# A change to a kernel

A Trainium2 kernel in Tile. Each change is traced through the code before it is run; then its result is given, and at the end why.

## The inputs

From the reference program:

~~~python
D_MODEL = 1024
BATCH = 1
SEQ = 1024
DEPTH = 1
HEAD_DIM = 64
N_HEADS_DIL = 8
N_HEADS_FOX = 8
D_DIL = N_HEADS_DIL * HEAD_DIM
D_FOX = N_HEADS_FOX * HEAD_DIM
D_MIX = D_DIL + D_FOX
D_IN = 3 * D_DIL + 3 * D_FOX + N_HEADS_FOX
DILATED_BRANCHES = ((128, 1), (512, 4), (2048, 16))
SEG = 128
BLOCK_Q = 128
N_BUCKETS = 32
MAX_DISTANCE = 2048
N_GROUPS = 4
EXPERTS_PER_GROUP = 8
N_EXPERTS = N_GROUPS * EXPERTS_PER_GROUP
TOP_K_IN_GROUP = 2
D_EXPERT = 256
EPS = 1e-6
SCALE = HEAD_DIM ** -0.5
NEG_INF = -1e30
kernel_name = "hymba_dilated_fox_hmoe_layer"
_drawn_inputs = setup_inputs
def setup_inputs(seed: int = 0) -> dict:
    key = jax.random.key(seed)
    ks = jax.random.split(key, 20)
    f32 = jnp.float32
    nrm = lambda k, shape, s: jax.random.normal(k, shape, f32) * s
    return {
        "x": nrm(ks[0], (BATCH, SEQ, D_MODEL), 1.0),
        "w_in": nrm(ks[1], (DEPTH, D_MODEL, D_IN), D_MODEL ** -0.5),
        "b_forget": 2.0 + nrm(ks[2], (DEPTH, N_HEADS_FOX), 0.5),
        "attn_norm": 1.0 + nrm(ks[3], (DEPTH, D_MODEL), 0.02),
        "out_norm_dil": 1.0 + nrm(ks[4], (DEPTH, D_DIL), 0.02),
        "out_norm_fox": 1.0 + nrm(ks[5], (DEPTH, D_FOX), 0.02),
        "w_out": nrm(ks[6], (DEPTH, D_MIX, D_MODEL), D_MIX ** -0.5),
        "ffn_norm": 1.0 + nrm(ks[7], (DEPTH, D_MODEL), 0.02),
        "w_router_group": nrm(ks[8], (DEPTH, D_MODEL, N_GROUPS), D_MODEL ** -0.5),
        "b_router_group": nrm(ks[9], (DEPTH, N_GROUPS), 0.01),
        "w_router_expert": nrm(ks[10], (DEPTH, D_MODEL, N_EXPERTS), D_MODEL ** -0.5),
        "b_router_expert": nrm(ks[11], (DEPTH, N_EXPERTS), 0.01),
        "w_expert_gate": nrm(ks[12], (DEPTH, N_EXPERTS, D_MODEL, D_EXPERT), D_MODEL ** -0.5),
        "w_expert_up": nrm(ks[13], (DEPTH, N_EXPERTS, D_MODEL, D_EXPERT), D_MODEL ** -0.5),
        "w_expert_down": nrm(ks[14], (DEPTH, N_EXPERTS, D_EXPERT, D_MODEL), D_EXPERT ** -0.5),
        "rel_bias": nrm(ks[15], (N_BUCKETS, N_HEADS_DIL), 0.5),
        "final_norm": 1.0 + nrm(ks[16], (D_MODEL,), 0.02),
    }
def setup_inputs(seed=0):
    import zlib
    import numpy as np
    out = dict(_drawn_inputs(seed))
    spreads = {}
    factors = {'out_norm_dil': 3.134,
     'out_norm_fox': 3.173,
     'ffn_norm': 2.757,
     'b_router_group': 6.914,
     'b_router_expert': 4.002,
     'final_norm': 2.867}
    for name, (base, spread) in spreads.items():
        noise = np.random.default_rng([zlib.crc32(name.encode()), seed]).standard_normal(out[name].shape)
        drawn = base * np.exp(spread * noise) if base else spread * noise
        out[name] = __import__('jax').numpy.asarray(drawn.astype(out[name].dtype))
    for name, factor in factors.items():
        out[name] = (out[name] * factor).astype(out[name].dtype)
    return out
~~~

## The kernel

This version passes the check below. Parts that the changes do not touch are left out, as marked.

~~~python
import math
from contextlib import ExitStack
import numpy as np
import concourse.bass as bass
import concourse.tile as tile
from concourse import mybir
from concourse._compat import with_exitstack
from concourse.masks import make_identity
F32 = mybir.dt.float32
F32R = mybir.dt.float32r
BF = mybir.dt.bfloat16
I32 = mybir.dt.int32
AF = mybir.ActivationFunctionType
ALU = mybir.AluOpType
AX = mybir.AxisListType
PSUM = bass.MemoryType.PSUM
DRAM = bass.MemoryType.DRAM
P = 128
T = 1024
D = 1024
NT = T // P
KT = D // P
NE = 32
FE = 256
EPS = 1e-6
NEG = -1e30
BIG = 3e38
RW = 1152
RC = 288
NR = 8
FIX1 = 1
GA = 0
KS = 1
GQ = lambda nc: nc.gpsimd
KEEP = 66
DV = 0
HS, HQ = 1, 1
EC, PL = 2, ()
LH = 0
S1 = 1
AHD = ("r2 r3", "r4 r5", "s0 r6 r7", "r8 d6", "d0 d1", "d2 d3", "r9", "d4 d5")
LATE = ("r10",)
FIX2 = 1
XF = (0, 0, 1, 1, 0, 0, 1, 2)
FSE, FSO = 25, 25
BT = 8
ORD = ((0, 1, 2, 3), (1, 2, 3, 0))
F7 = 41
NK = 3
SP = 1
OL0 = (20, 21, 22, 23)
OL1 = (20, 21, 22, 23)
LAG, LAG0 = 2, 52
AHEAD = 4
ND = 7
EV = 0
OOB = 4 * T
@with_exitstack
def hymba_layer(ctx, tc, x, w_in, b_forget, attn_norm, out_norm_dil, out_norm_fox, w_out, ffn_norm,
# ... lines 60 to 64 left out
    dram = ctx.enter_context(tc.tile_pool(name="dram", bufs=1, space=DRAM))
    const = ctx.enter_context(tc.tile_pool(name="const", bufs=1))
    bigp = ctx.enter_context(tc.tile_pool(name="bigp", bufs=4))
    ps = ctx.enter_context(tc.tile_pool(name="ps", bufs=1, space=PSUM))
    def bank(tag, bufs):
        return ps.tile([P, 512], F32, tag=tag, name=tag, bufs=bufs)
    b_s = lambda: bank("s", 3)
    b_pt = lambda: bank("pt", 2)
    b_pv = lambda: bank("pv", 1)
    b_pj = lambda: bank("pj", 2)
    R_d = dram.tile([8, RW], F32, name="R_d")
    G_d = dram.tile([8, P, RW], F32, name="G_d")
    C_d = dram.tile([8, T], F32, name="C_d")
    O_d = dram.tile([T, D], F32, name="O_d")
    XD_d = dram.tile([T, D], F32, name="XD_d")
    X2_d = dram.tile([T, D + 4], F32, name="X2_d")
    Y_d = dram.tile([2 * T, D], F32, name="Y_d")
    def bc_rows(src, n):
        return bass.AP(tensor=src.tensor, offset=src.offset, ap=[[0, P], [1, n]])
    def split(hi, lo, src, eng=None):
        ins = nc.scalar.activation(hi, src, AF.Copy)
        (eng or nc.vector).tensor_tensor(lo, src, hi, op=ALU.subtract)
        return ins
    warm = const.tile([P, 1], F32, name="warm")
    nc.vector.memset(warm, 1.0)
    nc.scalar.activation(warm, warm, AF.Sqrt)
    ident = const.tile([P, P], F32, name="ident")
    make_identity(nc, ident)
    identb = const.tile([P, P], BF, name="identb")
    nc.vector.tensor_copy(identb, ident)
    maskb = const.tile([P, P], BF, name="maskb")
    tri = const.tile([P, P], F32, name="tri")
    ones = const.tile([P, P], F32, name="ones")
    onesb = const.tile([P, P], BF, name="onesb")
    stri = const.tile([P, P], BF, name="stri")
    jp = const.tile([P, P], F32, name="jp")
    nc.gpsimd.iota(jp, pattern=[[1, P]], base=0, channel_multiplier=-1, allow_small_or_imprecise_dtypes=True)
    nc.vector.tensor_scalar(maskb, jp, 0.0, NEG, op0=ALU.is_gt, op1=ALU.mult)
    nc.vector.tensor_scalar(tri, jp, 0.0, None, op0=ALU.is_ge)
# ... lines 104 to 106 left out
    zeros = const.tile([P, P], F32, name="zeros")
    nc.vector.memset(zeros, 0.0)
    ssg = const.tile([P, 2, 4, NT], F32, name="ssg")
    rso = const.tile([P, 2, NT], F32, name="rso")
    hT = [bigp.tile([P, 4, T], F32R, tag="big", name=f"hT{i}") for i in range(4)]
    hTh = lambda kt: hT[kt // 4][:, kt % 4, :]
    hTl = lambda kt: hT[2 + kt // 4][:, kt % 4, :]
    wp = ctx.enter_context(tc.tile_pool(name="wst", bufs=1))
    raw_d, want = {}, []
    queued = []
    def hold(d, ins):
        tc.add_manual_dep(d.ins, ins.name,
                          mybir.DependencyInfo(mybir.DependencyClass.Sync, mybir.DependencyReason.DATA),
                          reason="bounded DMA backlog")
    def wload(dst, src, behind=None):
        d = nc.sync.dma_start(dst, src)
        queued.append(d.ins)
        if len(queued) > AHEAD:
            hold(d, queued[-1 - AHEAD])
        if behind is not None:
            hold(d, behind)
    NRING = 9
    def expert(i):
        q, c = divmod(i, 4)
        return 2 * q + (0, 16, 17, 1)[c]
    half = lambda tag: wp.tile([P, 2, 4, FE], F32, tag=tag, name="ring", bufs=2)
    ring = []
    def load_r(n, behind=None):
        if n >= 2 * NE:
            return
        i, h = divmod(n, 2)
        e = expert(i)
        for i, w in enumerate((w_gate, w_up)):
            wload(ring[n % NRING][:, i], w[e][h * 512:(h + 1) * 512, :].rearrange("(k p) f -> p k f", p=P), behind)
    with ExitStack() as actx:
        ap = actx.enter_context(tc.tile_pool(name="attn", bufs=1))
        gain = wp.tile([P, D], F32, tag="q2", name="gain", bufs=2)
        xpair = []
        def load_x(t):
            if t % 2 == 0:
                xpair.append(wp.tile([P, 2, D], F32, tag="q1", name="xt", bufs=2))
            xt = xpair[-1][:, t % 2]
            nc.sync.dma_start(xt, x[t * P:(t + 1) * P, :])
            return xt
        def norm_in(t, xt):
            sq = ap.tile([P, D], F32, tag="on", name="sq", bufs=1)
            ss = ap.tile([P, 1], F32, tag="nm", name="ss", bufs=8)
            nc.scalar.activation(sq, xt, AF.Square, accum_out=ss)
            rs = ap.tile([P, 1], F32, tag="nm", name="rs", bufs=8)
# ... lines 156 to 158 left out
            h = ap.tile([P, D], F32, tag="prob", name="h", bufs=4)
            nc.vector.scalar_tensor_tensor(h, xt, rs, gain, op0=ALU.mult, op1=ALU.mult)
            for g in range(2):
                tp = b_pt()
                for j in range(4):
                    kt = 4 * g + j
                    nc.tensor.transpose(tp[:, j * P:(j + 1) * P], h[:, kt * P:(kt + 1) * P], ident)
                tk = slice(t * P, (t + 1) * P)
                split(hT[g][:, :, tk], hT[2 + g][:, :, tk], tp.rearrange("p (k c) -> p k c", c=P))
        def bias_table():
            rb = ap.tile([P, P], F32, tag="pth", name="rb", bufs=3)
# ... lines 170 to 172 left out
            at = ap.tile([4, P], F32, tag="pth", name="at", bufs=3)
            nc.gpsimd.iota(at, pattern=[[1, P]], base=0, channel_multiplier=-32, allow_small_or_imprecise_dtypes=True)
            rn = ap.tile([4, P], F32, tag="pth", name="rn", bufs=3)
            nc.vector.tensor_scalar(rn, at, 0.0, NEG, op0=ALU.is_ge, op1=ALU.mult)
            nc.vector.scalar_tensor_tensor(rn, at, 8.0, rn, op0=ALU.is_lt, op1=ALU.mult)
            oh = ap.tile([P, 3, RC], F32, tag="prob", name="oh", bufs=4)
            nc.sync.dma_start(oh, onehot[0:P])
            on = ap.tile([4, 3, RC], F32, tag="prob", name="on", bufs=4)
            nc.sync.dma_start(on, onehot[P:P + 4])
            L = wp.tile([P, 3, RC], F32, tag="q1", name="L", bufs=2)
            M = ap.tile([P, RC], F32, tag="on", name="M", bufs=1)
            for d in range(3):
                bk = b_s()
                nc.tensor.matmul(bk[:, :RC], rb, oh[:, d, :], start=True, stop=False)
                nc.tensor.matmul(bk[:, :RC], rn, on[:, d, :], start=False, stop=True)
# ... lines 188 to 198 left out
        def load_w(c0, cn, kts=KT, k0=0, spare=False, eng=None, extra=0):
            raw = wp.tile([P, kts, cn + extra], F32, tag="wraw", name="wraw", bufs=2)
            rows = w_in[k0 * P:(k0 + kts) * P].rearrange("(k p) c -> p k c", p=P)
            nc.sync.dma_start(raw[:, :, 0:cn], rows[:, :, c0:c0 + cn])
            if extra:
                nc.sync.dma_start(raw[:, :, cn:], rows[:, :, 3072:3080])
                cn += extra
            if spare:
                hi = ap.tile([P, kts, cn], F32R, tag="bias", name="whi", bufs=2)
                lo = ap.tile([P, kts, cn], F32R, tag="bias", name="wlo", bufs=2)
            else:
                hl = wp.tile([P, 2, kts, cn], F32R, tag="whl", name="whl", bufs=2)
# ... lines 211 to 213 left out
        lf = ap.tile([P, 8, NT], F32, name="lf")
        bfb = ap.tile([P, 8], F32, name="bfb")
        nc.sync.dma_start(bfb, bc_rows(b_forget, 8))
        def forget_sum():
            tmp = ap.tile([P, 8, NT], F32, name="ftmp")
# ... lines 219 to 225 left out
            lfa = ap.tile([P, 8, NT], F32, name="lfa")
# ... lines 227 to 232 left out
            nct = ap.tile([64, P], F32, tag="prob", name="nct", bufs=4)
            nc.vector.tensor_scalar(nct, bk[:64, :P], -1.0, None, op0=ALU.mult)
            nc.sync.dma_start(C_d.rearrange("h (t j) -> (h t) j", j=P), nct)
        def load_v(quad):
            c0 = (1024 if quad < 2 else 2560) + (quad % 2) * 256
            return [load_w(c0, 256, 4, k0, extra=0 if quad else 8) for k0 in (0, 4)]
# ... lines 239 to 253 left out
        def new_v():
            return ap.tile([P, NT, 4, P], F32R, tag="vq", name="vq")
        def q_cols(pair):
            fox, j = divmod(pair, 4)
            return fox * 1536 + j * P
        def proj_qk(pair, wq=None):
            qb = q_cols(pair)
            both = [wp.tile([P, 2, T], F32R, tag=n, name=n, bufs=2) for n in ("q1", "q2", "k2")]
# ... lines 262 to 285 left out
        def load_bias(pair, hd):
            fox, j = divmod(pair, 4)
            h = 2 * j + hd
            bias = ap.tile([P, T], F32, tag="bias", name="bias", bufs=2)
            if fox:
                nc.sync.dma_start(bias, bass.AP(tensor=C_d.tensor, offset=C_d.offset + h * T, ap=[[0, P], [1, T]]))
            else:
                nc.sync.dma_start(G_d[h], bass.AP(tensor=R_d.tensor, offset=R_d.offset + h * RW, ap=[[0, P], [1, RW]]))
                nc.sync.dma_start(bias, bass.AP(tensor=G_d.tensor, offset=G_d.offset + h * P * RW + 127,
                                                ap=[[RW - 1, P], [1, T]]))
            return bias
        def scores(pr, fox, qk, bias, den, hd, st):
            q1, q2, k2 = qk
            for qq in range(2):
# ... lines 300 to 302 left out
                pt_ = ap.tile([P, T], F32, tag="prob", name="prob", bufs=4)
                nm = None
                for c0, n in ([(0, 384), (384, 256)] if qi == 4 else [(c, min(512, nk - c)) for c in range(0, nk, 512)]):
# ... lines 306 to 313 left out
                    nm2 = ap.tile([P, 1], F32, tag="nm", name="nm", bufs=8)
# ... lines 315 to 324 left out
        def values(pr, vq, vh, oT, hd, st):
            def trans_q(jj, qq, tp):
                diag = jj == st
                for kk in range(2):
                    kb = 2 * jj + kk
                    if diag and kk == 1:
                        if qq == 0:
                            continue
                        o = 256
                    else:
                        o = kk * 256 + qq * P
                    nc.tensor.transpose(tp[:, o:o + P], pr[qq][:, kb * P:(kb + 1) * P], ident)
            def trans(jj, tp=None):
                diag = jj == st
                if tp is None:
                    tp = b_pt()
                    trans_q(jj, 0, tp)
                trans_q(jj, 1, tp)
                n = 384 if diag else 512
                pth = ap.tile([P, 512], F32R, tag="pth", name="pth", bufs=3)
                ptl = ap.tile([P, 512], F32R, tag="ptl", name="ptl", bufs=3)
                split(pth[:, :n], ptl[:, :n], tp[:, :n])
                return pth, ptl
# ... lines 348 to 371 left out
            ol = ap.tile([64, 256], F32, tag="ol", name="ol", bufs=2)
            nc.scalar.activation(ol, pv[64:128, :256], AF.Copy)
            nc.vector.tensor_tensor(oT[hd * 64:hd * 64 + 64, st * 256:(st + 1) * 256], pv[0:64, :256], ol, op=ALU.add)
        def finish_pair(pair, oT, den):
            rden = ap.tile([P, NT, 2], F32, tag="rden", name="rden", bufs=2)
            nc.vector.reciprocal(rden, den)
            on = ap.tile([P, NT, 2, 64], F32, tag="on", name="on", bufs=1)
# ... lines 379 to 390 left out
            for t in range(NT):
                sc = ap.tile([P, P], F32, tag="sc", name="sc", bufs=2)
# ... lines 393 to 403 left out
        def load_wo(half):
            for k in range(4):
                if half == 0 and k < 2:
                    if k == 0:
                        raws = wp.tile([P, 2, D], F32, tag="whl", name="woraw2", bufs=2)
                    raw = raws[:, k]
                else:
                    raw = wp.tile([P, D], F32, tag="wraw", name="woraw", bufs=2)
# ... lines 412 to 416 left out
        def out_dil():
            load_wo(0)
            nxt = None
            xts_ = [wp.tile([P, 2, D], F32, tag=tag, name="xtd", bufs=2) for tag in ("q2", "k2")]
            ohl = wp.tile([P, 2, 2, 512], F32R, tag="q1", name="odhl", bufs=2)
            for t in range(NT + 1):
                cur = nxt
                if t < NT:
                    rows = slice(t * P, (t + 1) * P)
                    ot = wp.tile([P, 512], F32, tag="wraw", name="otd", bufs=2)
# ... lines 427 to 469 left out
        for i, _ in enumerate(g0):
# ... lines 471 to 473 left out
        gT = const.tile([P, KT], F32, name="gT")
        nc.sync.dma_start(gT, ffn_norm.rearrange("o (k p) -> p (o k)", p=P))
        gO = const.tile([P, 2, 4], F32, name="gO")
# ... lines 477 to 479 left out
        first, last = ORD[0][0], ORD[1][3]
# ... lines 481 to 483 left out
        def run_fill(upto):
            nonlocal fdone
            while fill is not None and fdone < upto:
                fdone += 1
                next(fill, None)
        def values_of(u, pr):
            p, hd, st = u
            if st == first and hd == 0:
                oTs[p] = ap.tile([P, T], F32, tag="oT", name="oT", bufs=1)
            yield from values(pr, vqs[p // 2], (p % 2) * 2 + hd, oTs[p], hd, st)
            if st == last and hd == 1:
                squares.append(finish_pair(p, oTs[p], dens[p]))
                next(squares[-1])
        nfill, fsteps, steps = 0, 1, 0
        pend = None
        squares = []
        for u in units + [None]:
            sc = iter(())
            if u is not None:
                p, hd, st = u
                if hd == 0 and st == first:
                    run_fill(999)
                    dens[p] = ap.tile([P, NT, 2], F32, tag="den", name="den", bufs=2)
                    fill, fdone, steps = None, 0, 0
                    if p == 7:
                        wo = [bigp.tile([P, 4, D], F32R, tag="big", name=f"wo{i}") for i in range(4)]
# ... lines 510 to 514 left out
                next(sc)
            if pend is not None:
                xf = XF[4 * pend[0][1] + pend[0][2]]
                if xf:
# ... lines 519 to 528 left out
            pend = (u, pr)
            if u is not None and hd == 1 and st == 1:
                nc.sync.dma_start(Y_d[p * 256:(p + 1) * 256, :].rearrange("(q r) (b c) -> q (r b) c", r=2, c=P),
                                  zeros[:, None, :].to_broadcast([P, 16, P]))
            if u is not None and p == 7 and hd == 0 and st == ORD[0][1]:
                for n, tag in enumerate(("whl", "whl")):
                    ring.append(half(tag))
                    load_r(n)
            if u is not None and hd == 0 and st == first:
                if p // 2 not in vqs:
                    wv = load_v(p // 2)
                    vqs[p // 2] = new_v()
# ... lines 541 to 553 left out
    mw = ctx.enter_context(tc.tile_pool(name="mw", bufs=1))
    rdp = ctx.enter_context(tc.tile_pool(name="rdp", bufs=1))
    def row(name, i):
        pool, tag = ((mw, "row"), (wp, "wraw"))[i % 2]
        return pool.tile([P, D + 4], F32, tag=tag, name=name, bufs=2)
    big_pair = lambda name: bigp.tile([P, 2, 2, 4, FE], F32, tag="big", name=name)
    big_gw = lambda name: bigp.tile([P, 2, 2, 2, 512], F32R, tag="big", name=name)
    pairA = big_pair("rpairA")
    gws = [big_gw("gw0")]
    rdx_ = bigp.tile([P, 2, 2, D], F32, tag="big", name="rdx")
    rdx = [rdx_[:, i] for i in range(2)]
    gws.append(big_gw("gw1"))
    q2a, q1a = half("q2"), half("q1")
    ring += [half("q2"), half("k2"), q1a, q2a, half("k2"), half("q1")]
    ring.append(pairA[:, 0])
    rdx.append(pairA[:, 1].rearrange("p i k f -> p (i k f)").rearrange("p (k d) -> p k d", k=2))
    def load_d(e, behind=None):
        if e % ND < 4:
            rd = rdp.tile([P, 2, D], F32, tag="rd", name="rd", bufs=4)
        else:
            rd = rdx[e % ND - 4]
        wload(rd, w_down[expert(e)].rearrange("(k p) f -> p k f", p=P), behind)
        raw_d[e] = rd
    def split_quarter(raw, m, eng=None):
        w, q = gws[m // 2 % 2][:, m % 2], m % 2
        src = raw[:, :, 2 * q:2 * q + 2, :].rearrange("p i k f -> p k i f")
        hi, lo = (w[:, i].rearrange("p k (i f) -> p k i f", f=FE) for i in range(2))
        split(hi, lo, src, eng)
    def split_half(n, eng=None, load=True):
        if n < 2 * NE:
            for q in range(2):
                split_quarter(ring[n % NRING], 2 * n + q, (nc.gpsimd, None)[q] if eng == 'mix' else eng)
            if n and load:
                want.append(n + NRING)
                while len(want) > (LAG if n >= LAG0 else 0):
                    load_r(want.pop(0))
    def gather(xg, src_ix):
        return nc.gpsimd.indirect_dma_start(out=xg, out_offset=None, in_=X2_d[:, :],
                                     in_offset=bass.IndirectOffsetOnAxis(ap=src_ix, axis=0),
                                     bounds_check=T - 1, oob_is_err=False)
    def trans_x(xg):
        tps = []
        for g in range(2):
            tp = b_pt()
            for j in range(4):
                kt = 4 * g + j
                nc.tensor.transpose(tp[:, j * P:(j + 1) * P], xg[:, kt * P:(kt + 1) * P], ident)
            tps.append(tp)
        return tps
    def evac_x(tp, j, g):
        side = j % 3 == 1
        xt = [x_[g][:, :, 0::3] if side else x_[g][:, :, 1:3] for x_ in (xh, xl)]
        src = lambda k: tp[:, k * P:(k + 1) * P].rearrange("p (b c) -> p b c", b=2)
        for k in range(4):
            nc.scalar.activation(xt[0][:, k], src(k), AF.Copy, scale=gT[:, 4 * g + k:4 * g + k + 1])
        for k in range(4):
            nc.vector.scalar_tensor_tensor(xt[1][:, k], src(k), gT[:, 4 * g + k:4 * g + k + 1], xt[0][:, k].bitcast(F32),
                                           op0=ALU.mult, op1=ALU.subtract)
    def after(*ins):
        st = ExitStack()
        for i in ins:
            st.enter_context(tc.issue_after(i))
        return st
    dstM = const.tile([P, 3, 8], I32, name="dstM")
    srcM = const.tile([P, 3, 8], I32, name="srcM")
    srcF = const.tile([P, 3, 2], I32, name="srcF")
    srcF0 = const.tile([P, 2], I32, name="srcF0")
    eqA = const.tile([P, 2, 8], F32, name="eqA")
    L = mw.tile([P, NT, 40], F32, name="Lg")
    mx = mw.tile([P, NT, 2, 8], F32, name="mx")
    with tc.tile_pool(name="p4", bufs=1) as p4:
        rraw = rdp.tile([P, KT, 40], F32, tag="rd", name="rraw", bufs=4)
# ... lines 626 to 629 left out
        wr = p4.tile([P, KT, 80], F32R, name="wr")
# ... lines 631 to 635 left out
        br = p4.tile([P, 40], F32, name="br")
# ... lines 637 to 639 left out
        io = const.tile([P, P], F32, name="io")
        nc.gpsimd.iota(io, pattern=[[1, P]], base=0, channel_multiplier=0, allow_small_or_imprecise_dtypes=True)
        dst1 = p4.tile([P, NT, 2], F32, name="dst1")
        nc.gpsimd.iota(dst1, pattern=[[2 * P, NT], [1, 2]], base=-OOB, channel_multiplier=2,
                       allow_small_or_imprecise_dtypes=True)
        table = b_pv()
        acc = const.tile([P, NT + 1, NE], BF, name="acc")
        nc.vector.memset(acc[:, 0, :], 0.0)
        sgn = p4.tile([P, NE], F32, name="sgn")
        nc.vector.memset(sgn, 1.0)
        for down_ in (slice(1, 16, 2), slice(16, 32, 2)):
            nc.vector.memset(acc[0:1, 0, down_], 1.0 - P)
            nc.vector.memset(sgn[:, down_], -1.0)
        tm = p4.tile([P, 2, 8], F32, name="tm")
        nc.vector.memset(tm, 0.0)
        E_k = const.tile([P, NT, 2], F32, name="E_k")
        POS = const.tile([P, NT, 2], F32, name="POS")
        VALS = const.tile([P, NT, 2, 2], F32R, name="VALS")
        rs2 = p4.tile([P, NT], F32, name="rs2")
        rms2 = p4.tile([P, NT], F32, name="rms2")
        def load_o(g):
            ot = rdp.tile([P, 4, 512], F32, tag="rd", name="ot", bufs=4)
            nc.sync.dma_start(ot, O_d[g * 512:(g + 1) * 512, 512:].rearrange("(t p) c -> p t c", p=P))
            return [ot[:, t] for t in range(4)]
        def norm_o(t, ot):
            nc.scalar.activation(ot, ot, AF.Copy, scale=rso[:, 1, t:t + 1])
            oh_ = p4.tile([P, 512], F32R, tag="oTh", name="oTh", bufs=2)
            ol_ = p4.tile([P, 512], F32R, tag="oTl", name="oTl", bufs=2)
            tp = b_pt()
            for j in range(4):
                nc.tensor.transpose(tp[:, j * P:(j + 1) * P], ot[:, j * P:(j + 1) * P], ident)
            split(oh_, ol_, tp)
            return oh_, ol_
        def load_xd(t):
            xt = row("x4", t)
            nc.sync.dma_start(xt[:, 0:D], XD_d[t * P:(t + 1) * P, :])
            return xt
        hi_done = {}
        def out_proj(t, o, x2):
            rows = slice(t * P, (t + 1) * P)
            oh_, ol_ = o
            ss = p4.tile([P, 2], F32, tag="ss", name="ss", bufs=2)
            for n in range(2):
                c = slice(n * 512, (n + 1) * 512)
                bk = b_s()
                for k in range(4):
                    ks = slice(k * P, (k + 1) * P)
                    nc.tensor.matmul(bk, oh_[:, ks], wo[2][:, k, c], start=(k == 0), stop=False)
                    nc.tensor.matmul(bk, oh_[:, ks], wo[3][:, k, c], start=False, stop=False)
# ... lines 689 to 705 left out
        def router(t, x2):
            hs = []
            for g in range(2):
# ... lines 709 to 712 left out
                hx = p4.tile([P, 4, 2, P], F32R, tag="h2", name="h2", bufs=2)
# ... lines 714 to 722 left out
            ls = p4.tile([80, 256], F32, tag="ls", name="ls", bufs=1)
# ... lines 724 to 730 left out
        V = nc.vector
        V.tensor_copy(VALS, dst1[:, :, :, None].to_broadcast([P, NT, 2, 2]))
        meta = p4.tile([P, NT, 4], F32, name="meta")
        V.memset(meta, 0.0)
        def gates():
            Q = GQ(nc)
            tl = lambda shape, name: p4.tile([P] + shape, F32, name=name)
# ... lines 738 to 758 left out
        def route(t):
            tl = lambda shape, name, dt=F32: p4.tile([P] + shape, dt, tag=name, name=name, bufs=1 if name in ("pm", "Os", "sel4") else 2)
# ... lines 761 to 778 left out
            O = tl([2, NE], "Ohot")
# ... lines 780 to 796 left out
            for k in range(2):
                po = p4.tile([P, P], F32R, tag=f"po{k}", name=f"po{k}", bufs=1)
# ... lines 799 to 802 left out
        def route_last():
            a, n = NT - 2, 2
            spare = p4.tile([P, 512], F32R, tag="oTl", name="rspare", bufs=2)
# ... lines 806 to 816 left out
            rhs = p4.tile([P, 512], F32R, tag="oTh", name="rlast", bufs=2)[:, 0:n * 2 * NE].rearrange(
# ... lines 818 to 829 left out
            O = spare[:, 0:n * 2 * NE].bitcast(F32).rearrange("p (t k e) -> p t k e", t=n, k=2)
            V.tensor_tensor(O, io[:, None, None, 0:NE].to_broadcast([P, n, 2, NE]),
                            ek[:, :, :, None].to_broadcast([P, n, 2, NE]), op=ALU.is_equal)
            Ab = p4.tile([P, n, NE], BF, name="Abl")
# ... lines 834 to 847 left out
            for i in range(n):
                for k in range(2):
                    po = p4.tile([P, P], F32R, tag=f"po{k}", name=f"po{k}", bufs=1)
# ... lines 851 to 856 left out
        def keep(n):
            for _ in range(n):
                nc.tensor.matmul(idle[:, 0:(NT - 2) * NE], onesb, acc[:, 0:NT - 2, :].rearrange("p t e -> p (t e)"),
                                 start=True, stop=True)
# ... lines 861 to 914 left out
        LO, HI, ALL = slice(0, 64), slice(64, P), slice(0, P)
        V.tensor_scalar(eqA, tab[:, 0], 0.0, None, op0=ALU.is_equal)
        V.tensor_tensor(tm[HI, 0], eqA[HI, 0], tab[LO, 1, 0], op=ALU.mult)
        off0 = p4.tile([P, 2], I32, name="off0")
# ... lines 919 to 930 left out
    def load_y():
        yys = []
        for i in range(NT // 2):
            yy = bigp.tile([P, 2, 2, D], F32, tag="big", name="fy")
            for k in range(2):
                t = 2 * i + k
                nc.sync.dma_start(yy[:, k], Y_d[2 * t * P:2 * (t + 1) * P, :].rearrange("(p k) c -> p k c", k=2))
                yys.append(yy[:, k])
        return yys
    early = {}
    def combine_kept(t, bks, ks):
        for n, bk in enumerate(bks):
            for i in ks:
                for q in range(2):
                    nc.tensor.matmul(bk, hots[i // 2][:, i % 2, t], kept[i][:, q, n * 512:(n + 1) * 512],
                                     start=False, stop=(i == NK - 1 and q == 1), skip_group_check=True)
    def second_rows(t, yy):
        bks = [(b_pt, b_pj, b_s)[t % 3]() for _ in range(2)]
        for n, bk in enumerate(bks):
            if t == 0:
                nc.tensor.matmul(bk, hots[0][:, 0, t], kept[0][:, 0, n * 512:(n + 1) * 512], start=True, stop=True)
            nc.scalar.activation(bk, yy[:, 1, n * 512:(n + 1) * 512], AF.Copy)
        return bks
    def final(yys, combine):
        if not combine:
            for yy in yys:
                nc.gpsimd.tensor_tensor(yy[:, 0, :], yy[:, 0, :], yy[:, 1, :], op=ALU.add)
        def finish_out(t):
            o, ss = yys[t][:, 0, :], sss[t]
            nc.vector.reciprocal(ss, ss)
            halves = [slice(0, D)] if t < NT - 1 else [slice(0, 512), slice(512, D)]
            for c in halves:
                (nc.gpsimd if t in PL and combine else nc.vector).scalar_tensor_tensor(
                    o[:, c], o[:, c], ss, gain_l[:, c], op0=ALU.mult, op1=ALU.mult)
                nc.sync.dma_start(out[t * P:(t + 1) * P, c], o[:, c])
        sss = []
        for t, yy in enumerate(yys):
            o = yy[:, 0, :]
            if combine:
                combine_kept(t, early[t], range(NK - 1 if t < EC else 0, NK))
                if t + 2 < NT:
                    early[t + 2] = second_rows(t + 2, yys[t + 2])
                for n, bk in enumerate(early.pop(t)):
                    c = slice(n * 512, (n + 1) * 512)
                    nc.vector.tensor_tensor(o[:, c], o[:, c], bk, op=ALU.add)
            if t:
                finish_out(t - 1)
            ss = mo.tile([P, 1], F32, tag="fss", name="fss", bufs=3)
            if t < NT - 1:
                nc.scalar.activation(yy[:, 1, :], o, AF.Square, accum_out=ss)
            else:
                s2 = [mo.tile([P, 1], F32, tag="gate", name="fs2", bufs=2) for _ in range(2)]
                for n in range(2):
                    c = slice(n * 512, (n + 1) * 512)
                    nc.scalar.activation(yy[:, 1, c], o[:, c], AF.Square, accum_out=s2[n])
                nc.vector.tensor_tensor(ss, s2[0], s2[1], op=ALU.add)
            nc.scalar.activation(ss, ss, AF.Sqrt, scale=1.0 / D, bias=epsT)
            sss.append(ss)
        finish_out(NT - 1)
    mo = ctx.enter_context(tc.tile_pool(name="mo", bufs=1))
    xh, xl = ([mo.tile([P, 4, 4, 64], F32R, name=f"{n}{g}") for g in range(2)] for n in ("xh", "xl"))
    def gate_up(gu, c0, h):
        for k in range(4):
            kt = 4 * h + k
            wh, wl = (gws[h][:, k // 2, i, k % 2] for i in range(2))
            ah, al = (a[h][:, k].rearrange("p b c -> p (b c)")[:, c0:c0 + P] for a in (xh, xl))
            nc.tensor.matmul(gu, ah, wh, start=(kt == 0), stop=False)
            nc.tensor.matmul(gu, ah, wl, start=False, stop=False)
            nc.tensor.matmul(gu, al, wh, start=False, stop=(kt == KT - 1))
    def gate_cols(parts):
        gs = mo.tile([P, 2], F32, tag="gate", name="gate", bufs=2)
        for to, xg, rows, first, mask in parts:
            g = gs[to]
            nc.scalar.activation(g[:, 0:1], xg[rows, D:D + 1], AF.Copy, scale=1.0 if mask is None else mask[rows])
            nc.vector.tensor_scalar(g[:, 1:2], xg[rows, D + 2:D + 3], first[rows], xg[rows, D + 1:D + 2],
                                    op0=ALU.mult, op1=ALU.add)
        return gs
    def act_mul(gu, gs):
        sg = mo.tile([P, FE], F32, tag="sg", name="sg", bufs=1)
        nc.scalar.activation(sg, gu[:, 0:256], AF.Silu, scale=gs[:, 0:1])
        nc.vector.scalar_tensor_tensor(sg, sg, gs[:, 1:2], gu[:, 256:512], op0=ALU.mult, op1=ALU.mult)
        return sg
    def trans_h(hm):
        tp = b_pv()
        for j in range(2):
            nc.tensor.transpose(tp[:, j * P:(j + 1) * P], hm[:, j * P:(j + 1) * P], ident)
        ht = mo.tile([P, 256], F32, tag="ht", name="ht", bufs=1)
        nc.scalar.activation(ht, tp[:, :256], AF.Copy)
        return ht
    def down(ht, rd, parts):
        bks = []
        for n in range(2):
            bks.append(b_s())
            for j in range(2):
                nc.tensor.matmul(bks[n], ht[:, j * P:(j + 1) * P], rd[:, j, n * 512:(n + 1) * 512],
                                 start=(j == 0), stop=(j == 1))
        for of, xg, rows, w in parts:
            for n in range(2):
                y = xg[rows, n * 512:(n + 1) * 512]
                if w is None:
                    nc.vector.tensor_tensor(y, y, bks[n][of], op=ALU.add)
                else:
                    nc.vector.scalar_tensor_tensor(y, y, w[rows], bks[n][of], op0=ALU.mult, op1=ALU.add)
    def scatter(y, dst_ix):
        return nc.gpsimd.indirect_dma_start(out=Y_d[:, :], out_offset=bass.IndirectOffsetOnAxis(ap=dst_ix, axis=0),
                                     in_=y, in_offset=None, bounds_check=2 * T - 1, oob_is_err=False)
    def overflow_list():
# ... lines 1038 to 1042 left out
        lim = mo.tile([NE, 7], F32, name="lim")
        nc.gpsimd.iota(lim, pattern=[[P, 7]], base=P, channel_multiplier=0, allow_small_or_imprecise_dtypes=True)
        more = mo.tile([NE, 7], F32, name="more")
        nc.vector.tensor_tensor(more, cb[:NE, 0:7], lim, op=ALU.is_gt)
        ov = mo.tile([NE, 1], F32, name="ov")
        nc.vector.tensor_reduce(ov, more, axis=AX.X, op=ALU.add)
        desc = mo.tile([NE, 1], F32, name="desc")
        nc.vector.tensor_scalar(desc, cb[:NE, NO:NO + 1], 0.0, None, op0=ALU.is_gt)
        cm = mo.tile([NE, NO], BF, name="cm")
# ... lines 1052 to 1054 left out
        shb = mo.tile([NE, NE], BF, name="shb")
# ... lines 1056 to 1060 left out
        conf = mo.tile([NE, 1], F32, name="conf")
        nc.vector.tensor_scalar(conf, pc[:NE, 0:1], 1.5 * P, None, op0=ALU.is_gt)
        nc.vector.tensor_tensor(ov, ov, conf, op=ALU.add)
        ovb = mo.tile([NE, NO], BF, name="ovb")
# ... lines 1065 to 1069 left out
        stt = mo.tile([NE, 1], F32, name="stt")
        nc.vector.tensor_copy(stt, sb_[:NE, 0:1])
        en = mo.tile([NE, 1], F32, name="en")
# ... lines 1073 to 1075 left out
        ind = mo.tile([NE, NO], BF, name="ind")
        nc.vector.scalar_tensor_tensor(ind, io[:NE, 0:NO], en, i1, op0=ALU.is_lt, op1=ALU.mult)
        vals = mo.tile([NE, 4, P], BF, tag="ht", name="vals", bufs=1)
        nc.gpsimd.iota(vals[:, 0, :], pattern=[[0, P]], base=0, channel_multiplier=1, allow_small_or_imprecise_dtypes=True)
        nc.vector.tensor_copy(vals[:, 1, :], stt.to_broadcast([NE, P]))
        nc.vector.tensor_copy(vals[:, 2, :], conf.to_broadcast([NE, P]))
        nc.vector.tensor_copy(vals[:, 3, :], desc.to_broadcast([NE, P]))
        yield None
        lb_ = b_pj()
        rows = [vals[:, 0, :], vals[:, 1, :], onesb[:NE], vals[:, 2, :], vals[:, 3, :]]
        for i, v in enumerate(rows):
            nc.tensor.matmul(lb_[:, i * NO:(i + 1) * NO], v, ind, start=True, stop=True)
        yield None
        lst = ones[:, 0:5 * NO].rearrange("p (i r) -> p i r", r=NO)
        nc.vector.tensor_copy(lst, lb_[:, 0:5 * NO].rearrange("p (i r) -> p i r", r=NO))
        nov = mo.tile([P, 1], F32, name="nov")
        nc.vector.tensor_reduce(nov, lst[:, 2, :], axis=AX.X, op=ALU.add)
        novi = mo.tile([P, 1], I32, name="novi")
        nc.vector.tensor_copy(novi, nov)
        rr = mo.tile([P, 1], F32, name="rr")
        nc.vector.memset(rr, 0.0)
        over.extend((lst, novi, rr))
    RI = (0, 2, 1)
    def gsrc(j):
        if j < 5 and j % 3 == 0:
            return srcF0[:, j // 3:j // 3 + 1]
        return (srcF if j < 5 else srcM)[:, RI[j % 3], j // 3:j // 3 + 1]
    hts = {}
    xgs = [row(f"xg{i}", i) for i in range(4)] + [mo.tile([P, D + 4], F32, name="xg4")]
    NX = len(xgs)
    gd = [gather(xgs[j], gsrc(j)) for j in range(NX)]
    for i, op in enumerate(LATE):
        (load_r if op[0] == "r" else load_d)(int(op[1:]), gd[GA].ins if i >= LH else None)
    for g, tp in enumerate(trans_x(xgs[0])):
        evac_x(tp, 0, g)
    par = mo.tile([P, 3, 8], I32, name="par")
    nc.vector.tensor_scalar(par, dstM, 1, None, op0=ALU.bitwise_and)
    firstM = mo.tile([P, 3, 8], F32, name="firstM")
    nc.vector.tensor_scalar(firstM, par, 0, None, op0=ALU.is_equal)
    mkA = mo.tile([P, 2, 8], F32, name="mkA")
    nc.vector.tensor_scalar(mkA, eqA, -1.0, 1.0, op0=ALU.mult, op1=ALU.add)
    fA1 = mo.tile([P, 8], F32, name="fA1")
    nc.vector.tensor_copy(fA1, firstM[:, 1])
    nc.vector.memset(fA1[0:64], 1.0)
    epsT = mo.tile([P, 1], F32, name="epsT")
    nc.vector.memset(epsT, EPS)
    tok0 = mo.tile([P, NT], F32, name="tok0")
    nc.gpsimd.iota(tok0, pattern=[[P, NT]], base=0, channel_multiplier=0, allow_small_or_imprecise_dtypes=True)
    srcL = mo.tile([P, NK], F32, name="srcL")
    rel = mo.tile([P, NK, NT], F32, name="rel")
    kept, hots, over = [], [], []
    NO = 24
    nob = mo.tile([P, NO], BF, name="nob")
    nc.vector.memset(nob, -1.0)
    hms = {}
    ET = mybir.EngineType
    with tc.manual_schedule(engines={ET.PE, ET.Pool, ET.Activation, ET.DVE}):
        def job(i):
            q, c = divmod(i, 4)
            x0, xq, x1 = (xgs[(3 * q + k) % NX] for k in range(3))
            f0, f1, fq = (firstM[:, k, q:q + 1] for k in range(3))
            m0, m1 = (mkA[:, k, q:q + 1] for k in range(2))
            e0, e1 = (eqA[:, k, q:q + 1] for k in range(2))
            return ((((ALL, x0, ALL, f0, m0),), ((ALL, x0, ALL, f0),), 64),
                    (((LO, x0, HI, f0, e0), (HI, xq, HI, fq, None)), ((LO, x0, HI, None), (HI, xq, HI, fq)), 128),
                    (((LO, xq, LO, fq, None), (HI, x1, LO, f1, e1)), ((LO, xq, LO, fq), (HI, x1, LO, f1)), 0),
                    (((ALL, x1, ALL, f1, m1),), ((ALL, x1, ALL, fA1[:, q:q + 1]),), 64))[c]
        def finish(i, ht):
            q, c = divmod(i, 4)
            j = 3 * q + c - 1
            if c and 0 < j < 3 * 8 - 4:
                gather(xgs[(j + 4) % NX], gsrc(j + 4))
            down(ht, raw_d.pop(i), job(i)[1])
            if c:
                y = xgs[j % NX][:, 0:D]
                if j < 3 * 7:
                    sc = scatter(y, dstM[:, RI[c - 1], q:q + 1])
                    if j >= 3 * 7 - HS:
                        hold(sc, queued[-HQ])
                else:
                    if i == NE - 2:
                        hts[0] = trans_h(hms.pop(NE - 1))
                    yk = wp.tile([P, 2, D], F32R, tag=("q1", "k2", "q1")[c - 1], name="yk", bufs=2)
                    for n in range(2):
                        cc = slice(n * 512, (n + 1) * 512)
                        split(yk[:, 0, cc], yk[:, 1, cc], y[:, cc])
                    kept.append(yk)
            if i + ND < NE:
                load_d(i + ND)
        def token_onehot(i):
            if i % 2 == 0:
                hots.append(wp.tile([P, 2, NT, P], F32R, tag=("k2", "q2")[i // 2], name="oh", bufs=2))
            nc.vector.tensor_tensor(hots[i // 2][:, i % 2], io[:, None, :].to_broadcast([P, NT, P]),
                                    rel[:, i, :, None].to_broadcast([P, NT, P]), op=ALU.is_equal)
        for e in range(NE):
# ... lines 1171 to 1176 left out
            gu = b_pj()
            cols, _, c0 = job(e)
            gs = gate_cols(cols)
            gate_up(gu, c0, 0)
            split_half(2 * e + 2)
            if e == NE - 1:
                finish(e - 2, ht)
            if e:
                ht = trans_h(hms.pop(e - 1))
            tps = None
            if e % 4 != 2 and e + 1 < NE:
                j = 3 * ((e + 1) // 4) + (e + 1) % 4
                tps = trans_x(xgs[j % NX])
                evac_x(tps[0], j, 0)
            if e in OL0:
                next(ol_steps, None)
            gate_up(gu, c0, 1)
            if tps and EV == 0:
                evac_x(tps[1], j, 1)
            hms[e] = act_mul(gu, gs)
            if tps and EV == 1:
                evac_x(tps[1], j, 1)
            if SP == 0:
                split_half(2 * e + 3)
            if e in OL1:
                next(ol_steps, None)
            if 0 < e < NE - 2:
                finish(e - 1, ht)
            if tps and EV == 2:
                evac_x(tps[1], j, 1)
            if NE - 1 - NK <= e < NE - 1:
                token_onehot(e - (NE - 1 - NK))
            if SP == 1:
                split_half(2 * e + 3)
        finish(NE - 2, ht)
        yys = load_y()
        for t in range(EC):
            early[t] = second_rows(t, yys[t])
            combine_kept(t, early[t], (0,))
        finish(NE - 1, hts[0])
        for t in range(EC):
            combine_kept(t, early[t], (1,))
        gain_l = rdp.tile([P, D], F32, tag="rd", name="gain_l", bufs=4)
# ... lines 1220 to 1224 left out
    with tc.For_i(0, n_over, 1):
# ... lines 1226 to 1233 left out
        es = mo.tile([P, 5], F32, name="es")
        nc.vector.tensor_reduce(es, s16, axis=AX.X, op=ALU.add)
        off = mo.tile([P, 1], F32, name="off")
        nc.vector.tensor_tensor(off, rr, es[:, 1:2], op=ALU.subtract)
        nc.vector.tensor_tensor(off, off, es[:, 3:4], op=ALU.subtract)
        nc.vector.tensor_scalar(off, off, float(P), float(P), op0=ALU.mult, op1=ALU.add)
        ei = mo.tile([P, 1], I32, name="ei")
# ... lines 1241 to 1243 left out
        for h in range(2):
            r = half("q2")
            for i, w in enumerate((w_gate, w_up)):
                nc.sync.dma_start(r[:, i], w[bass.ds(e_reg, 1), h * 512:(h + 1) * 512, :]
                                  .rearrange("o (k p) f -> p (o k) f", p=P))
            for q in range(2):
                split_quarter(r, 2 * h + q)
        ovd = rdp.tile([P, 2, D], F32, tag="rd", name="ovd", bufs=4)
        nc.sync.dma_start(ovd, w_down[bass.ds(e_reg, 1)].rearrange("o (k p) f -> p (o k) f", p=P))
        pq = tri[:, 32:48].rearrange("p (t k) -> p t k", k=2)
        pc = mo.tile([P, 2], F32, name="pc")
# ... lines 1255 to 1262 left out
        for g in range(2):
            po = rdp.tile([P, 8, P], F32R, tag="rd", name="po2", bufs=4)
# ... lines 1265 to 1267 left out
            for i in range(8):
                nc.tensor.matmul(tb2[:, 0:2], po[:, i], VALS[:, g * 4 + i // 2, i % 2, :],
                                 start=(g + i == 0), stop=(g == 1 and i == 7))
        t2 = mo.tile([P, 1], F32, name="t2")
        nc.vector.tensor_copy(t2, tb2[:, 0:1])
        d2 = mo.tile([P, 1], I32, name="d2")
        nc.vector.tensor_scalar(d2, t2, float(OOB), None, op0=ALU.add)
        c2 = mo.tile([P, 1], I32, name="c2")
        c2b = mo.tile([P, 1], I32, name="c2b")
        nc.vector.tensor_scalar(c2, d2, 1, None, op0=ALU.logical_shift_right)
        f2 = mo.tile([P, 1], F32, name="f2")
        nc.vector.tensor_scalar(c2b, d2, 1, None, op0=ALU.bitwise_and)
        nc.vector.tensor_scalar(f2, c2b, 0, None, op0=ALU.is_equal)
        gather(xgs[0], c2)
        for g, tp in enumerate(trans_x(xgs[0])):
            evac_x(tp, 0, g)
        gu = b_pj()
# ... lines 1285 to 1305 left out
_INS = ["x", "w_in", "b_forget", "attn_norm", "out_norm_dil", "out_norm_fox", "w_out", "ffn_norm",
        "w_router_group", "b_router_group", "w_router_expert", "b_router_expert",
        "w_expert_gate", "w_expert_up", "w_expert_down", "rel_bias", "final_norm"]
def kernel(**inputs):
# ... lines 1310 to 1313 left out
    for name in _INS:
        a = np.ascontiguousarray(inputs[name])
        arrays[f"in_{name}"] = a
        args.append(nc.dram_tensor(f"in_{name}", a.shape, mybir.dt.from_np(a.dtype), kind="ExternalInput").ap())
    oh = _bias_onehot()
    arrays["bias_onehot"] = oh
    args.append(nc.dram_tensor("bias_onehot", oh.shape, F32, kind="ExternalInput").ap())
    args.append(nc.dram_tensor("out_0", (1, T, D), F32, kind="ExternalOutput").ap())
# ... lines 1322 to 1326 left out
~~~

## The check

Each version is built for the chip and then run in the instruction-level simulator with its race detector on. The run must end, and the outputs must be finite and agree with the reference within bounds. A version can fail by a data race, a semaphore race, a deadlock, NaN or inf, wrong values, a read of memory that it has not written, or a refusal by the build. The simulator fills memory that was never written with NaN and refuses most reads of bytes that still belong to an earlier tile. Tile gives a tile its slot at its first write; tiles of one tag take their slots in the order in which the code first writes them, while other ready work may be reordered; a deadlock over slots is found when the kernel is built.

## Change 1, to the kernel above

~~~diff
--- before.py
+++ after.py
@@ -38,8 +38,8 @@
 EC, PL = 2, ()
 LH = 0
 S1 = 1
-AHD = ("r2 r3", "r4 r5", "s0 r6 r7", "r8 d6", "d0 d1", "d2 d3", "r9", "d4 d5")
-LATE = ("r10",)
+AHD = ("r2 r3", "r4 r5", "s0 r6 r7", "r8", "d0 d1", "d2 d3", "", "d4 d5")
+LATE = ("r9",)
 FIX2 = 1
 XF = (0, 0, 1, 1, 0, 0, 1, 2)
 FSE, FSO = 25, 25
@@ -52,7 +52,7 @@
 OL1 = (20, 21, 22, 23)
 LAG, LAG0 = 2, 52
 AHEAD = 4
-ND = 7
+ND = 6
 EV = 0
 OOB = 4 * T
 @with_exitstack
@@ -125,7 +125,7 @@
             hold(d, queued[-1 - AHEAD])
         if behind is not None:
             hold(d, behind)
-    NRING = 9
+    NRING = 8
     def expert(i):
         q, c = divmod(i, 4)
         return 2 * q + (0, 16, 17, 1)[c]
@@ -556,17 +556,15 @@
     def row(name, i):
         pool, tag = ((mw, "row"), (wp, "wraw"))[i % 2]
         return pool.tile([P, D + 4], F32, tag=tag, name=name, bufs=2)
-    big_pair = lambda name: bigp.tile([P, 2, 2, 4, FE], F32, tag="big", name=name)
     big_gw = lambda name: bigp.tile([P, 2, 2, 2, 512], F32R, tag="big", name=name)
-    pairA = big_pair("rpairA")
+    dhl = bigp.tile([P, 2, 2, D], F32R, tag="big", name="dhl")
     gws = [big_gw("gw0")]
     rdx_ = bigp.tile([P, 2, 2, D], F32, tag="big", name="rdx")
     rdx = [rdx_[:, i] for i in range(2)]
     gws.append(big_gw("gw1"))
     q2a, q1a = half("q2"), half("q1")
-    ring += [half("q2"), half("k2"), q1a, q2a, half("k2"), half("q1")]
-    ring.append(pairA[:, 0])
-    rdx.append(pairA[:, 1].rearrange("p i k f -> p (i k f)").rearrange("p (k d) -> p k d", k=2))
+    ring += [half("k2"), half("q2"), q1a, q2a, half("k2"), half("q1")]
+    dhi, dlo = (dhl[:, i] for i in range(2))
     def load_d(e, behind=None):
         if e % ND < 4:
             rd = rdp.tile([P, 2, D], F32, tag="rd", name="rd", bufs=4)
@@ -619,7 +617,7 @@
     srcF = const.tile([P, 3, 2], I32, name="srcF")
     srcF0 = const.tile([P, 2], I32, name="srcF0")
     eqA = const.tile([P, 2, 8], F32, name="eqA")
-    L = mw.tile([P, NT, 40], F32, name="Lg")
+    L = mw.tile([P, NT, 40], F32, tag="Lg", name="Lg", bufs=1)
     mx = mw.tile([P, NT, 2, 8], F32, name="mx")
     with tc.tile_pool(name="p4", bufs=1) as p4:
         rraw = rdp.tile([P, KT, 40], F32, tag="rd", name="rraw", bufs=4)
@@ -1010,20 +1008,47 @@
         nc.scalar.activation(sg, gu[:, 0:256], AF.Silu, scale=gs[:, 0:1])
         nc.vector.scalar_tensor_tensor(sg, sg, gs[:, 1:2], gu[:, 256:512], op0=ALU.mult, op1=ALU.mult)
         return sg
-    def trans_h(hm):
+    def trans_h(hm, in_three=False):
         tp = b_pv()
         for j in range(2):
             nc.tensor.transpose(tp[:, j * P:(j + 1) * P], hm[:, j * P:(j + 1) * P], ident)
+        if in_three:
+            hh = mo.tile([P, 256], F32R, tag="ht", name="hh", bufs=1)
+            hl = mw.tile([P, NT, 40], F32R, tag="Lg", name="hl", bufs=1).rearrange("p t e -> p (t e)")[:, 0:256]
+            split(hh, hl, tp[:, :256])
+            return hh, hl
         ht = mo.tile([P, 256], F32, tag="ht", name="ht", bufs=1)
         nc.scalar.activation(ht, tp[:, :256], AF.Copy)
         return ht
+    def down_split(rd, j):
+        split(dhi[:, j], dlo[:, j], rd[:, j])
+    def residual(parts):
+        (_, xg, rows, w), = parts
+        bks = [b_s() for _ in range(2)]
+        for n, bk in enumerate(bks):
+            nc.scalar.activation(bk, xg[rows, n * 512:(n + 1) * 512], AF.Copy, scale=w)
+        return bks
+    def project(ht, rd, bks=None):
+        first, bks = bks is None, bks or [b_s() for _ in range(2)]
+        for n, bk in enumerate(bks):
+            c = slice(n * 512, (n + 1) * 512)
+            for j in range(2):
+                js = slice(j * P, (j + 1) * P)
+                if isinstance(ht, tuple):
+                    trio = ((ht[0], dhi[:, j, c]), (ht[0], dlo[:, j, c]), (ht[1], dhi[:, j, c]))
+                else:
+                    trio = ((ht, rd[:, j, c]),)
+                for i, (a, w) in enumerate(trio):
+                    nc.tensor.matmul(bk, a[:, js], w, start=first and j + i == 0,
+                                     stop=(j == 1 and i == len(trio) - 1), skip_group_check=not first)
+        return bks
+    def evict(bks, parts):
+        (_, xg, rows, _), = parts
+        for n, bk in enumerate(bks):
+            nc.scalar.activation(xg[rows, n * 512:(n + 1) * 512], bk, AF.Copy)
     def down(ht, rd, parts):
-        bks = []
-        for n in range(2):
-            bks.append(b_s())
-            for j in range(2):
-                nc.tensor.matmul(bks[n], ht[:, j * P:(j + 1) * P], rd[:, j, n * 512:(n + 1) * 512],
-                                 start=(j == 0), stop=(j == 1))
+        add(project(ht, rd), parts)
+    def add(bks, parts):
         for of, xg, rows, w in parts:
             for n in range(2):
                 y = xg[rows, n * 512:(n + 1) * 512]
@@ -1140,12 +1165,23 @@
                     (((LO, x0, HI, f0, e0), (HI, xq, HI, fq, None)), ((LO, x0, HI, None), (HI, xq, HI, fq)), 128),
                     (((LO, xq, LO, fq, None), (HI, x1, LO, f1, e1)), ((LO, xq, LO, fq), (HI, x1, LO, f1)), 0),
                     (((ALL, x1, ALL, f1, m1),), ((ALL, x1, ALL, fA1[:, q:q + 1]),), 64))[c]
+        through_psum = lambda i: i % 4 in (0, 3) and i < NE - 1
+        in_three = lambda i: i % 4 == 0
         def finish(i, ht):
+            finish_b(i, finish_a(i, ht))
+        def finish_a(i, ht, bks=None):
             q, c = divmod(i, 4)
             j = 3 * q + c - 1
             if c and 0 < j < 3 * 8 - 4:
                 gather(xgs[(j + 4) % NX], gsrc(j + 4))
-            down(ht, raw_d.pop(i), job(i)[1])
+            return project(ht, raw_d.pop(i), bks)
+        def finish_b(i, bks):
+            q, c = divmod(i, 4)
+            j = 3 * q + c - 1
+            if through_psum(i):
+                evict(bks, job(i)[1])
+            else:
+                add(bks, job(i)[1])
             if c:
                 y = xgs[j % NX][:, 0:D]
                 if j < 3 * 7:
@@ -1177,17 +1213,25 @@
             gu = b_pj()
             cols, _, c0 = job(e)
             gs = gate_cols(cols)
+            base = None
+            if in_three(e):
+                down_split(raw_d[e], 0)
+            elif e and in_three(e - 1):
+                down_split(raw_d[e - 1], 1)
+                base = residual(job(e - 1)[1])
             gate_up(gu, c0, 0)
             split_half(2 * e + 2)
             if e == NE - 1:
                 finish(e - 2, ht)
             if e:
-                ht = trans_h(hms.pop(e - 1))
+                ht = trans_h(hms.pop(e - 1), in_three(e - 1))
             tps = None
             if e % 4 != 2 and e + 1 < NE:
                 j = 3 * ((e + 1) // 4) + (e + 1) % 4
                 tps = trans_x(xgs[j % NX])
                 evac_x(tps[0], j, 0)
+            if e and e % 4 == 0:
+                base = residual(job(e - 1)[1])
             if e in OL0:
                 next(ol_steps, None)
             gate_up(gu, c0, 1)
@@ -1200,14 +1244,20 @@
                 split_half(2 * e + 3)
             if e in OL1:
                 next(ol_steps, None)
+            bks = None
             if 0 < e < NE - 2:
-                finish(e - 1, ht)
+                bks = finish_a(e - 1, ht, base)
+                if not through_psum(e - 1):
+                    finish_b(e - 1, bks)
+                    bks = None
             if tps and EV == 2:
                 evac_x(tps[1], j, 1)
             if NE - 1 - NK <= e < NE - 1:
                 token_onehot(e - (NE - 1 - NK))
             if SP == 1:
                 split_half(2 * e + 3)
+            if bks:
+                finish_b(e - 1, bks)
         finish(NE - 2, ht)
         yys = load_y()
         for t in range(EC):
~~~

### Trace

1. Hunks in order.
   - `AHD` loses `d6` and `r9`, and one entry becomes "". `LATE` becomes `r9`.
   - `ND` goes 7→6 and `NRING` 9→8.
   - `pairA` (tag "big") gives way to `dhl` [P,2,2,D] F32R, 16 KiB. `rdx` keeps two halves. The ring order starts k2, q2.
   - `L` gets tag "Lg", shared with the new `hl`.
   - `trans_h` gains a split form, and `down_split`, `residual`, `project`, `evict` and `add` are new; they touch tags "ht" and "Lg", PSUM "s", and `dhl`.
   - `finish` is split into `finish_a` and `finish_b`, and the loop places them, the residual seed and the weight splits.

2. Does the ring have eight entries, each free before its reload? `ring` is whl, whl, k2, q2, q1a, q2a, k2, q1, which is eight. r8 goes to index 0, after `s0` in `AHD`. r9 goes to index 1, as r10 did with nine entries. Then `split_half(2)` queues 10 into index 2, just read. A middle trip, n=30, loads 38 into index 6, just read. With `LAG` 2, n=52 and 53 hold 60 and 61, n=54 issues 60, and n=57 issues 63. `load_r` drops n ≥ 64. r63 is issued at e=27 and split at e=30. No half is skipped.

3. Down weights: `e % ND < 4` takes tag "rd", and remainders 4 and 5 take `rdx[0]` and `rdx[1]`. d0 to d5 are still in `AHD`. `finish_b(0)` loads d6 after the matmuls on d0, and `finish_b(25)` loads d31. `down_split(raw_d[e], 0)` at e=4 finds d4. At e=8, d8 was loaded by `finish_b(2)` at e=3. At e=28, d28 came from `finish_b(22)`. The pop happens in `finish_a(e-1)`, later than `down_split(raw_d[e - 1], 1)`. Every key exists.

4. Do the tail tiles find slots under the manual engine order? `token_onehot(0)` at e=28 wants k2. Index 2 was last read by `split_half(58)`, earlier in e=28, so the swap of k2 and q2 serves this. Hots at e=30 want q2: index 3 ended at n=59. The yk of job 29 wants q1: index 4 ended at n=60. The yk of job 30 wants the other k2: index 6 ended at n=62. The yk of job 31 wants q1: index 7 ended at n=63, in e=30. None waits on later work.

5. "big" has four slots. The first writes run gw0 (`s0`), rdx (d4), gw1, then `dhl` at e=0, behind the four `wo` tiles. `dhl` is last read by job 28 at e=29, before `load_y`. Job 31's weights have 31 % 6 = 1, so they lie in "rd" and not in a slot `load_y` needs. Space does not grow: `dhl` matches `pairA`, and `hl` has L's shape.

6. `hl` takes L's slot at e=1. The printed loop and tail never read `L`. Its readers (`route`, `route_last`, `gates`) are partly left out, but all run inside p4, before the expert loop. `hh` uses "ht" at 1 KiB, as `ht` does.

7. Operands: `split(hh, hl, tp[:, :256])` has one PSUM input on ScalarE, then PSUM minus SBUF on VectorE, so a single tensor input comes from PSUM. `dhi` and `dlo` are written in both j before `project` at e+1. The trio multiplies F32R by F32R with 512 columns. The product leaves out only lo·lo, which is small. Legal.

8. Residual arithmetic: job c=0 has `(ALL, x0, ALL, f0)` and c=3 has `(ALL, x1, ALL, fA1)`, so the single-part unpacking fits. y·w seeded and then added to equals the old `scalar_tensor_tensor`. Is y final when it is read? For job 3 at e=4, job 2's add into x1[LO] ran in `finish_b(2)` at e=3. Job 0's x0 is untouched before e=1. Between seed and `evict`, `finish_a(3)` gathers into `xgs[6 % 5]` = 1, while x1 is index 2. `finish_a(5)` at e=6 gathers into index 2, after job 3's scatter at e=4. The gather of job 2 (j=1) fills index 0, scattered at job 1. The data order holds.

9. Bank occupancy: `residual` holds two of three "s" banks from early in e=1 to the end of e=1. Job 1 at e=2 needs the third and the first, and the first is freed by `evict`. At e=4 and e=5, two jobs in succession seed. Job 3's `evict` closes e=4 before the seed of e=5. ScalarE writes the seed, PE accumulates, ScalarE evicts, and no later instruction is needed by an earlier one.

10. Could the shared "ht" with `vals` now deadlock? `vals` waits for PE's `project`. That needs `ht` (ScalarE, earlier), `rd` (loaded earlier) and "s" banks freed by `evict` (ScalarE, earlier), so nothing stands behind the stalled writes. The next `trans_h` waits for the matmul on `vals`. PE reaches that through `trans_x`, whose pt banks were evacuated in an earlier trip. It holds.

11. Does start=False add onto a ScalarE seed? By the Trainium skill's PSUM page, ScalarE writes leave `has_written` alone, and a matmul without `first_mm` adds only where the bit is set. A previous 512-column group on 128 partitions sets all of them. In steady state, the "s" users are `project` groups 512 wide, with bits set. At e=4 the banks were last covered by jobs 1 and 2 or by the accumulation of job 0, which sets bits too. Closed for the printed loop.

12. At e=1 the seeded banks come from p4. `out_proj` is printed with full 512-column groups in `b_s()`. The bank of `idle`, written 192 columns wide, and the banks in `router`, `route`, `route_last` and `overflow_list` are left out. A narrow start=True group last in a seeded bank would drop the residual there. The printed overflow bank is `b_pj`. No printed line puts a narrow group there.

13. `AHD`'s empty entry is parsed in left-out lines. Job 27's `hold(sc, queued[-HQ])` names r63's load, issued at e=27, whose slot was freed at e=26. Jobs 29 to 31 are not seeded: job 31 has `i < NE - 1` false and uses `add`. `trans_h(hms.pop(NE - 1))` still follows job 30's matmuls.

14. Weighing: slots, order, operands and arithmetic close. The riskiest new access is job 0's accumulation at e=1 onto `residual`'s seed. The printed `nc.tensor.matmul(bk, oh_[:, ks], wo[2][:, k, c], start=(k == 0), stop=False)` covers it, unless a left-out narrow group intervenes. If it fails, finite wrong values would come first. The forecast is a pass.

Verdict before the run: it passes the check (chance of passing: 66 in 100).

### Result

The version passed the check. It also gave the right result on a Trainium2 chip.

## Why change 1 passed

A near version deadlocked:

~~~text
DeadlockException: Deadlock detected!
Tile gain_l_10662 (needed by I-10663, InstDMACopy from kernel.py::1274) is waiting for a slot of tag 'rd' of pool 'rdp' (bufs=4); all of that tag's slots are held by rd_10058, rd_10153, rd_9853, rd_9958.
Tile oh_10387 (needed by I-10388, InstTensorTensor from kernel.py::1207) is waiting for a slot of tag 'k2' of pool 'wst' (bufs=2); all of that tag's slots are held by ring_6650, ring_6651.
Tile fy_10614 (needed by I-10615, InstDMACopy from kernel.py::937) is waiting for a slot of tag 'big' of pool 'bigp' (bufs=4); all of that tag's slots are held by fy_10611, gw0_6644, gw1_6646, rpairA_6643.
[cut]
~~~

From that version to this one (the hunks that bear on the fault; 7 others are left out):

~~~diff
--- before.py
+++ after.py
@@ -565,7 +564,6 @@
     gws.append(big_gw("gw1"))
     q2a, q1a = half("q2"), half("q1")
-    ring += [half("q2"), half("k2"), q1a, q2a, half("k2"), half("q1")]
-    dhi = pairA[:, 0].rearrange("p i k f -> p (i k f)").rearrange("p (k d) -> p k d", k=2).bitcast(F32R)
-    rdx.append(pairA[:, 1].rearrange("p i k f -> p (i k f)").rearrange("p (k d) -> p k d", k=2))
+    ring += [half("k2"), half("q2"), q1a, q2a, half("k2"), half("q1")]
+    dhi, dlo = (dhl[:, i] for i in range(2))
     def load_d(e, behind=None):
         if e % ND < 4:
~~~

The tightest place is the slot for the first token one-hot tile. `token_onehot(0)` runs at e=28 with tag "k2". VectorE's order is manual, and the closing `split_half(2 * e + 3)` comes after it.

With `NRING = 8` the last visits are n=58 to index 2 and n=59 to index 3. The line `ring += [half("k2"), half("q2"), q1a, q2a, half("k2"), half("q1")]` puts k2 at indices 2 and 6. `split_half(58)`, earlier in e=28, therefore frees one k2 slot.

The near version had `[half("q2"), half("k2"), q1a, q2a, half("k2"), half("q1")]`, so k2 stood at 3 and 6, last read at n=59 and n=62, both behind the one-hot write. The message shows this: `oh_10387`, needed by the InstTensorTensor I-10388, waits for 'k2', held by `ring_6650` and `ring_6651`. VectorE would have to pass I-10388 to reach the split that releases index 3. The `gain_l` and `fy` waits are likely downstream, being tail loads whose slots depend on work behind that stall.

Before the change nine entries protected the same order: index 3 ended at n=57, in e=27. The rule is code order plus the builder's slot rule. The separate `dhl` is not what the message names.

The trace in hindsight. Step 4 decided it: n=58 is index 2, split by `split_half(2 * e + 2)` at e=28 before the one-hot write; it names the swap as serving this. Its other slots also recount (59, 60, 62, 63).



Steps 6, 12 and 13 rested partly on left-out lines: readers of `L`, narrow groups in "s" banks, parsing of the empty `AHD` entry. Step 5's place for gw1 among the first writes is a guess, since the s1 call is not printed. The result settles, for these inputs, that the seeded residual of job 0 at e=1 is kept, in the simulator and on the chip, and that the empty entry builds.

To carry over. When a ring of buffers is resized under a manual engine order, recompute each entry's last split modulo the new size, and check that a later tile borrowing that tag is written after that split on the same engine.
